# A change to a kernel

A Trainium2 kernel in raw Bass. Each change is traced through the code before it is run; then its result is given, and at the end why.

## The inputs

From the reference program:

~~~python
D_MODEL = 1024
BATCH = 1
SEQ = 512
DEPTH = 2
HEAD_DIM = 64
ROPE_THETA = 10000.0
Q_BLOCK = 128
A_HEADS = 8
A_KV_HEADS = 2
A_WINDOW = 128
B_HEADS = 4
IDX_HEADS = 4
IDX_DIM = 64
IDX_TOPK_MAX = 256
IDX_W_SCALE = (IDX_HEADS * IDX_DIM) ** -0.5
C_HEADS = 4
C_NOPE = 64
C_ROPE = 32
C_V = 64
C_Q_RANK = 256
C_KV_RANK = 128
A_Q = A_HEADS * HEAD_DIM
A_KV = A_KV_HEADS * HEAD_DIM
B_Q = B_HEADS * HEAD_DIM
B_KV = HEAD_DIM
IDX_Q = IDX_HEADS * IDX_DIM
IN_SPLITS = (A_Q, A_KV, A_KV, B_Q, B_KV, B_KV, IDX_Q, IDX_DIM, IDX_HEADS, C_Q_RANK, C_KV_RANK, C_ROPE)
IN_COLS = A_Q + 2 * A_KV + B_Q + 2 * B_KV + IDX_Q + IDX_DIM + IDX_HEADS + C_Q_RANK + C_KV_RANK + C_ROPE
MIX_WIDTH = A_HEADS * HEAD_DIM + B_HEADS * HEAD_DIM + C_HEADS * C_V
N_EXPERTS = 16
N_GROUPS = 4
EXPERTS_PER_GROUP = N_EXPERTS // N_GROUPS
TOP_K = 2
D_EXPERT = 256
DEEPNORM_ALPHA = (2 * DEPTH) ** 0.25
DEEPNORM_BETA = (8 * DEPTH) ** -0.25
LN_EPS = 1e-5
RMS_EPS = 1e-6
N_A_LAYERS = DEPTH // 2
def setup_inputs(seed=0):
    out = dict(first_inputs(seed))
    for name, value in second_inputs(seed + 1).items():
        if name != "x":
            out[name + "_2"] = value
    return out
def setup_inputs(seed=0):
    import zlib
    import numpy as np
    out = dict(_drawn_inputs(seed))
    spreads = {}
    factors = {'attn_sinks': 6.903, 'c_q_norm_g': 8.0, 'c_kv_norm_g': 8.0}
    for name, (base, spread) in spreads.items():
        noise = np.random.default_rng([zlib.crc32(name.encode()), seed]).standard_normal(out[name].shape)
        drawn = base * np.exp(spread * noise) if base else spread * noise
        out[name] = __import__('jax').numpy.asarray(drawn.astype(out[name].dtype))
    for name, factor in factors.items():
        out[name] = (out[name] * factor).astype(out[name].dtype)
    return out
~~~

## The kernel

This version passes the check below. Parts that the changes do not touch are left out, as marked.

~~~python
from contextlib import ExitStack
import numpy as np
import concourse.bass as bass
from concourse import mybir
F32, F32R, I32 = mybir.dt.float32, mybir.dt.float32r, mybir.dt.int32
ALU = mybir.AluOpType
ACT = mybir.ActivationFunctionType
AX = mybir.AxisListType
P, T, D, L = 128, 512, 1024, 2
KD = D // P
NT = T // P
HD = 64
ALPHA = float((2 * L) ** 0.25)
LN_EPS, RMS_EPS = 1e-5, 1e-6
TOPK = 128
E, TOKG = 16, 4
RING = 2
SLOT = 12 * P + 32
GK = 11
MASKED = -1.0e30
CAUSAL = -1.0e38
TAKEN = -3.0e38
J_ROPE, N_ROPE, J_UP, J_OUT, N_JOBS = 6, 11, 17, 18, 18 + 8 + 96
A_ROPE, A_UP, A_OUT, A_ROUTER, A_MOE, N_ACC = 6, 17, 25, 33, 34, 130
J_MOE = J_OUT + 8
UNITS = 64
UNITS_D = 64 * 1
W_FULL, W_KR, W_VA, W_VB, W_UP, W_DOWN = KD * P, KD * 64, KD * P, KD * 68, 12 * P, GK * P
TWO_PI = (6.28125, 0.0019350051879882812, 3.019916050561733e-07)
PI_BELOW = 3.1415925
def build_program(nc, a, out):
    gates_dram = nc.dram_tensor("gates_scratch", (E, T), F32, kind="Internal").ap()
    keys_dram = [nc.dram_tensor(f"keys_scratch_{n}", (P, KD * T), F32R, kind="Internal").ap() for n in ("hi", "lo")]
    with ExitStack() as ctx:
        cursor = [(nc.sbuf_base + 63) // 64 * 64]
        def sb(name, shape, dt=F32):
            size = int(np.prod(shape[1:])) * 4
            t = nc.alloc_sbuf_tensor_at(name, shape, dt, offset=cursor[0])
            cursor[0] += (size + 31) // 32 * 32
            assert cursor[0] <= nc.sbuf_usable_end, name
            return t
        def flat(t):
            return t[:, :, :].rearrange("p k t -> p (k t)")
        def one(ap, i):
            return ap[bass.ds(i, 1)].rearrange("a p n -> (a p) n")
        x = sb("x", [P, KD, T])
        xs_hi, xs_lo = sb("xs_hi", [P, KD, T], F32R), sb("xs_lo", [P, KD, T], F32R)
        stage = sb("w_stage", [P, RING, SLOT])
        w_hi, w_lo = sb("w_hi", [P, RING, SLOT], F32R), sb("w_lo", [P, RING, SLOT], F32R)
        sum1, sum2, sq = sb("sum1", [P, T]), sb("sum2", [P, T]), sb("squares", [P, 2, T])
# ... lines 51 to 53 left out
        pick = sb("pick", [P, 64])
# ... lines 55 to 70 left out
        va, vb, vc = sb("v_a", [P, NT, P]), sb("v_b", [P, NT, 68]), sb("v_c", [P, NT, 256])
        maskb = sb("mask_b", [P, NT, T])
        rl = sb("index_relu", [P, 2, T])
        prob, probt = sb("prob", [P, 4, T]), sb("prob_t", [P, 2, T])
# ... lines 75 to 88 left out
        dcol = sb("d_cols", [P, 2])
        dq, dv = sb("d_heads", [P, 6, T]), sb("d_v", [P, NT, 384])
        mask_d = sb("mask_d", [P, NT, T + 2 * P])
        dprob, dprobt = sb("d_prob", [P, 2, 768]), sb("d_prob_t", [P, 768])
        dm_hi, dm_lo = sb("d_mix_hi", [P, 4, T], F32R), sb("d_mix_lo", [P, 4, T], F32R)
# ... lines 94 to 97 left out
        ps = ctx.enter_context(nc.psum_tensor("ps", [P, 8, T], F32))
        STAT, RB, MB = 2, 3, 4
        sem = lambda name: ctx.enter_context(nc.semaphore(name))
# ... lines 101 to 107 left out
        consts_made = sem("consts_made")
        tile_ready, xs_hi_done, xs_ready = sem("tile_ready"), sem("xs_hi_done"), sem("xs_ready")
        sq_ready, sq_used = sem("squares_ready"), sem("squares_used")
        x_new, x_landed = sem("x_new"), sem("x_landed")
        stat_in, stat_full, rstd_ready, rb_full = sem("stat_in"), sem("stat_full"), sem("rstd_ready"), sem("rb_full")
# ... lines 113 to 134 left out
        JL, AL = N_JOBS // 2, N_ACC // 2
        SECOND = ["ffn0", "pool", "ffn1", "ffn2", "dilated", "ffn3"]
        PAIRS = {"f": 30, "p": 12, "d": 24}
        JS = {n: L * JL + sum(PAIRS[m[0]] for m in SECOND[:i]) for i, n in enumerate(SECOND)}
        AS = {n: L * AL + JS[n] - L * JL for n in SECOND}
        FILL = {"ffn0": 5, "pool": 6, "pool_out": 7, "ffn1": 8, "ffn2": 9, "dilated": 10, "ffn3": 11}
        NORM = {n: 6 + i for i, n in enumerate(
            ["ffn0", "ffn0_out", "pool", "pool_out", "ffn1", "ffn1_out", "ffn2", "ffn2_out",
             "dilated", "dilated_out", "ffn3", "ffn3_out"])}
        SQ = {n: 8 * (i - 6) + 32 for n, i in NORM.items()}
        X_NEW = {"ffn0": None, "pool": 0, "ffn1": 8, "ffn2": 16, "dilated": 24, "ffn3": 32}
        GAIN = {"ffn0": 0, "ffn0_out": 1, "pool": 2, "pool_out": 3, "ffn1": 4, "ffn1_out": 5, "ffn2": 6,
                "ffn2_out": 7, "dilated": 8, "dilated_out": 9, "ffn3": 10, "ffn3_out": 11, "keys": 12}
        COPIES = 12
        def units():
            for t in range(4):
                for h in range(2):
                    for qt in range(NT):
                        r, k0 = slice(64 * h, 64 * h + 64), max(qt - 1, 0)
                        yield dict(q=heads[r, t, qt * P:qt * P + P], keys=[(heads[r, 4, k0 * P:qt * P + P], 0)],
                                   W=(qt - k0 + 1) * P, mask=mask_a[:, (0 if qt else P):2 * P], scale=0.125,
                                   sink=4 * h + t, v=[va[:, b, 64 * h:64 * h + 64] for b in range(k0, qt + 1)],
                                   row=64 * h, tile=t, at=qt * P)
            for h in range(4):
                for qt in range(NT):
                    yield dict(q=qc[0:96, h, qt * P:qt * P + P], keys=[(kc[0:96, h, 0:qt * P + P], 0)],
                               W=(qt + 1) * P, mask=mask_c[:, (3 - qt) * P:T], scale=96 ** -0.5, sink=None,
                               v=[vc[:, b, 64 * h:64 * h + 64] for b in range(qt + 1)],
                               row=64 * (h % 2), tile=6 + h // 2, at=qt * P)
            for h in range(4):
                for qt in range(NT):
                    r = slice(64 * (h % 2), 64 * (h % 2) + 64)
                    yield dict(q=heads[r, 5 + h // 2, qt * P:qt * P + P], keys=[(heads[r, 7, 0:qt * P + P], 0)],
                               W=(qt + 1) * P, mask=maskb[:, qt, 0:(qt + 1) * P], scale=0.125, sink=None,
                               v=[vb[:, b, 0:64] for b in range(qt + 1)],
                               row=64 * (h % 2), tile=4 + h // 2, at=qt * P)
        def units_d():
            for h in range(2):
                r = slice(64 * h, 64 * h + 64)
                for c in range(4):
                    cols = slice(c * P, c * P + P)
                    yield dict(q=[dq[r, g, cols] for g in range(3)],
                               keys=[(dq[r, 3, :], 0), (dq[r, 4, cols], T), (dq[r, 5, cols], T + P)],
                               W=T + 2 * P, mask=c, scale=0.125, sink=None,
                               v=[dv[:, b, 64 * h:64 * h + 64] for b in range(4)]
                                 + [dv[:, c, g * P + 64 * h:g * P + 64 * h + 64] for g in (1, 2)],
                               row=64 * h, at=c * P)
        def by_class(t, ordered=False):
            return t.rearrange("p (c i) -> p c i", c=4) if ordered else t.rearrange("p (i c) -> p c i", c=4)
        def norm_tile(m):
            return (tmp, rot)[m // 2 % 2][:, m % 2, :]
        UN, UD = list(units()), list(units_d())
        IX = [(qt, h) for qt in range(1, NT) for h in range(4)]
        DEEP = dict(ring=4, scores=3, exps=2, mix=1, o_hi=2, o_lo=3, banks=(2, 3, 0, 1))
        WIDE = dict(ring=2, scores=2, exps=1, mix=0, o_hi=1, o_lo=1, banks=(2, 4))
        waited = sem("waited")
        def hold(eng, sem_, value):
            eng.wait_ge(sem_, value)
            eng.sem_inc(waited, 1)
        block = ctx.enter_context(nc.Block())
        @block.sync
        def _(sp):
            def load(jp, s, n, src):
                sp.wait_ge(w_split, 2 * jp + s + 1)
                sp.dma_start(stage[:, s, 0:n], src).then_inc(w_landed[s], 16)
# ... lines 200 to 234 left out
            for name in SECOND:
                j = JS[name]
                if name[0] == "f":
                    n = int(name[3])
                    for g in range(2):
                        first = 1 if n + g == 0 else 0
                        with sp.Fori(first, GK) as i:
                            for s in range(2):
                                load(j + 15 * g + i, s, W_FULL, one(a["f_gu"], n * 44 + g * 22 + s + 2 * i))
# ... lines 244 to 258 left out
                        load(j, s, W_FULL, a["d_qk"][s])
                    def pair(p):
                        with sp.Fori(1, 3) as i:
                            for s in range(2):
                                load(j + p * 5 + i, s, W_FULL, one(a["d_qk"], p * 6 + 2 * i + s))
                        with sp.Fori(0, 2) as i:
                            for s in range(2):
                                load(j + p * 5 + 3 + i, s, KD * 96, one(a["d_v"], p * 4 + 2 * i + s))
                    with sp.Fori(0, 3) as p:
                        pair(p)
                        for s in range(2):
                            load(j + p * 5 + 5, s, W_FULL, one(a["d_qk"], p * 6 + 6 + s))
                    pair(3)
                    with sp.Fori(0, 4) as i:
                        for s in range(2):
                            load(j + 20 + i, s, 4 * P, one(a["d_out"], 2 * i + s))
            for m in range(0, KD, 2):
                sp.wait_ge(y_final, m + 2)
                sp.dma_start(out[:, m * T:(m + 2) * T], x[:, m:m + 2, :].rearrange("p k t -> p (k t)")).then_inc(out_stored, 16)
            sp.wait_ge(out_stored, 64)
        @block.gpsimd
        def _(pool):
            nc.gpsimd.memset(ones[:, :], 1.0).then_inc(consts_made, 1)
            nc.gpsimd.memset(pick[:, :], 0.0)
            pool.drain()
            for i in range(8):
                nc.gpsimd.memset(pick[:, 9 * i:9 * i + 1], 1.0).then_inc(consts_made, 1)
            with pool.Fori(0, L) as l:
                hold(pool, kr_ready, l + 1)
                for h in range(4):
                    nc.gpsimd.tensor_copy(kc[64:96, h, :], krope[64:96, :]).then_inc(kr_copied, 1)
                hold(pool, gt_copied, l + 1)
                pool.dma_start(gates_dram, gates_t[:, :]).then_inc(gates_stored, 16)
                hold(pool, gates_stored, l * 16 + 16)
                with pool.Fori(0, E) as e:
                    hold(pool, gb_used, l * E + e + 1)
                    pool.dma_start(gb[:, :].rearrange("p (a t) -> p a t", a=1), gates_dram[bass.ds(e, 1), :].partition_broadcast(P)).then_inc(gb_landed, 16)
            hold(pool, place_free, L + 1)
            pool.dma_start(dcol[:, :], a["dcol"]).then_inc(pos_landed, 16)
            pool.dma_start(sum1[:, :].bitcast(I32).rearrange("p (a t) -> p a t", a=1), a["pos"].partition_broadcast(P)).then_inc(pos_landed, 16)
            hold(pool, hk_split, KD)
            for t, d in ((hs_hi, keys_dram[0]), (hs_lo, keys_dram[1])):
                pool.dma_start(d, t[:, GK - KD:GK, :].rearrange("p k t -> p (k t)")).then_inc(hk_stored, 16)
            hold(pool, hk_stored, 32)
            hold(pool, acc_full, 2 * (AS["ffn2"] + 30))
            for t, d in ((ks_hi, keys_dram[0]), (ks_lo, keys_dram[1])):
                pool.dma_start(flat(t), d).then_inc(hk_landed, 16)
            hold(pool, place_free, L + 3)
            pool.dma_start(flat(mask_d), a["mask_d"]).then_inc(mask_landed, 16)
        @block.tensor
        def _(pe):
            def three(o, lh, ll, rh, rl_, start, stop):
                pe.matmul(o, lh, rh, start=start, stop=False)
                pe.matmul(o, lh, rl_, start=False, stop=False)
                return pe.matmul(o, ll, rh, start=False, stop=stop)
            def begin(jp, s, ap, b):
                pe.wait_ge(w_split, 2 * jp + s + 1 + RING)
                pe.wait_ge(acc_free[b], ap + 1)
            def job(jp, s, ap, b, hi, lo, K=KD, M=P, waits=None, before=None):
                begin(jp, s, ap, b)
                for k in range(K):
                    if before is not None:
                        before(k)
                    if waits is not None:
                        pe.wait_ge(waits[0], waits[1] + k + 1)
                    last = three(ps[0:M, b, :], w_hi[:, s, k * M:k * M + M], w_lo[:, s, k * M:k * M + M],
                                 hi[:, k, :], lo[:, k, :], k == 0, k == K - 1)
                last.then_inc(acc_full, 1)
            def turn(n, b, N, bank):
                pe.wait_ge(v_evacuated, n + 1)
                for t in range(NT):
                    last = pe.transpose(ps[:, bank, t * N:t * N + N], rot[0:N, b, t * P:t * P + P], ident[0:N, 0:N])
                last.then_inc(v_turned, 1)
            def stats(n, tables):
                pe.wait_ge(stat_in, n + 1)
                for i, t in enumerate(tables):
                    for q in range(NT):
                        last = pe.matmul(ps[:, STAT, 4 * i + q:4 * i + q + 1], t[:, q * P:q * P + P], ones[:, 0:1],
                                         start=True, stop=True)
                last.then_inc(stat_full, 1)
            def add_stats(n0, m, values=None):
                pe.wait_ge(sq_ready, n0 + m + 1)
                for q in range(NT):
                    at = slice(q * P, q * P + P)
                    if values is not None:
                        pe.matmul(ps[:, STAT, 0:8], values[:, m, at], pick[:, 8 * q + 32:8 * q + 40],
                                  start=m == 0 and q == 0, stop=False)
                    last = pe.matmul(ps[:, STAT, 0:8], sq[:, m % 2, at], pick[:, 8 * q:8 * q + 8],
                                     start=m == 0 and q == 0 and values is None, stop=m == KD - 1 and q == NT - 1)
                last.then_inc(sq_used, 1)
            def with_stats(n0, tile_job, values=None):
                for m in range(KD + 2):
                    if m < KD:
                        tile_job(m)
                    if m >= 2:
                        add_stats(n0, m - 2, values)
            def spread(n, banks):
                pe.wait_ge(rstd_ready, n + 1)
                for i, b in enumerate(banks):
                    for q in range(NT):
                        last = pe.matmul(ps[:, b, q * P:q * P + P],
                                         small[:, 4 * i + q:4 * i + q + 1].to_broadcast([P, P]), ident[:, :],
                                         start=True, stop=True)
                last.then_inc(rb_full, 1)
            def scores(un, n, F):
                b = F["banks"][n % len(F["banks"])]
                q = un["q"] if isinstance(un["q"], list) else [un["q"]]
                for i, (k, at) in enumerate(un["keys"]):
                    w = k.shape[-1]
                    last = pe.matmul(ps[:, b + at // T, at % T:at % T + w], q[i], k, start=True, stop=True)
                last.then_inc(s_full, 1)
            def transposes(un, n, c0, probs, bank, ring):
                pe.wait_ge(p_norm, c0 + n + 1)
                for i in range(un["W"] // P):
                    last = pe.transpose(ps[:, bank + i // 4, (i % 4) * P:(i % 4) * P + P], probs[:, n % ring, i * P:i * P + P],
                                        ident[:, :])
                last.then_inc(pt_full, 1)
            def mix(un, n, c0, probs_t, o):
                pe.wait_ge(pt_copied, c0 + n + 1)
                if n >= 2:
                    pe.wait_ge(o_split, c0 + n - 1)
                nb = un["W"] // P
                for i in range(nb):
                    last = pe.matmul(o, un["v"][i], probs_t[:, i * P:i * P + P], start=(i == 0), stop=(i == nb - 1))
                last.then_inc(o_full, 1)
            def attend(U, c0, F, probs, t_bank, probs_t, o_of):
                N = len(U)
                for n in range(F["scores"]):
                    scores(U[n], n, F)
                for n in range(N + F["mix"]):
                    ahead = n + F["scores"]
                    if ahead < N and F is DEEP:
                        if ahead >= 4:
                            pe.wait_ge(masked, c0 + ahead - 3)
                        scores(U[ahead], ahead, F)
                    if n < N:
                        transposes(U[n], n, c0, probs, t_bank(n), F["ring"])
                    if ahead < N and F is WIDE:
                        scores(U[ahead], ahead, F)
                    m = n - F["mix"]
# ... lines 399 to 402 left out
            with pe.Fori(0, L) as l:
                j, c = l * JL, l * AL
                for i in range(4):
                    job(j + i // 2, i % 2, c + i // 2, i % 2, xs_hi, xs_lo, M=64 if i == 3 else P,
                        waits=(xs_ready, l * 16) if i == 0 else None)
                job(j + 2, 0, c + 2, 0, xs_hi, xs_lo)
                job(j + 2, 1, c + 2, 1, xs_hi, xs_lo, M=68)
                turn(2 * l, 0, P, 5)
                turn(2 * l + 1, 1, 68, 6)
                stats(l, [sum2, sum1])
                with pe.Fori(0, 5) as i:
                    for s in range(2):
                        job(j + 3 + i, s, c + 3 + i, s, xs_hi, xs_lo)
                spread(3 * l, [RB, MB])
                job(j + 8, 0, c + 8, 0, xs_hi, xs_lo)
                pe.wait_ge(w_split, 2 * (j + 8) + 2 + RING)
                for i in range(4):
# ... lines 420 to 441 left out
                for n, (qt, h) in enumerate(IX):
                    if n >= 2:
                        pe.wait_ge(ix_relu, l * len(IX) + n - 1)
                    r = slice(64 * (h % 2), 64 * (h % 2) + 64)
                    pe.matmul(ps[:, 2 + n % 2, 0:(qt + 1) * P], heads[r, 8 + h // 2, qt * P:qt * P + P],
                              heads[r, 10, 0:(qt + 1) * P], start=True, stop=True).then_inc(ix_full, 1)
# ... lines 448 to 452 left out
                attend(UN, u0_, DEEP, prob, lambda n: 4 + n % 2, lambda n: probt[:, n % 2, :],
                       lambda un, n: ps[un["row"]:un["row"] + 64, 6 + n % 2, 0:P])
                hold(pe, o_split, u0_ + UNITS)
                with_stats(l * 16, lambda m: job(j + 9 + m // 2, m % 2, c + 12 + (m + 1) // 2, 1 - m % 2, xs_hi, xs_lo), x)
                spread(3 * l + 1, [RB, MB])
                pe.wait_ge(wr_ready, 1)
                pe.wait_ge(acc_free[1], c + 17)
                for k in range(KD):
                    pe.wait_ge(xs_ready, l * 16 + 8 + k + 1)
                    last = three(ps[0:E, 1, :], wr_hi[:, k * E:k * E + E], wr_lo[:, k * E:k * E + E],
                                 xs_hi[:, k, :], xs_lo[:, k, :], k == 0, k == KD - 1)
                last.then_inc(acc_full, 1)
                hold(pe, logits_copied, l + 1)
                for t in range(NT):
                    last = pe.transpose(ps[:, STAT, t * E:t * E + E], gates_t[:, t * P:t * P + P], ident[0:E, 0:E])
                last.then_inc(logits_full, 1)
                jm, cm = j + J_MOE // 2, c + A_MOE // 2
                def gate_up(q, i):
                    for s in range(2):
                        job(jm + q * 12 + i, s, cm + q * 12 + i, s, xs_hi, xs_lo)
                gate_up(0, 0)
                pe.wait_ge(gates_ready, l + 1)
                for t in range(NT):
                    last = pe.transpose(ps[0:E, STAT, t * P:t * P + P], rt[:, 0, t * E:t * E + E], ident[:, :])
                last.then_inc(gt_full, 1)
                with pe.Fori(0, 3) as q:
                    with pe.Fori(1, 8) as i:
                        gate_up(q, i)
                    with pe.Fori(0, 4) as i:
                        for s in range(2):
                            job(jm + q * 12 + 8 + i, s, cm + q * 12 + 8 + i, s, hs_hi, hs_lo,
                                waits=(h_ready, l * 32 + q * 8) if s == 0 else None)
                    gate_up(q + 1, 0)
                with pe.Fori(1, 8) as i:
                    gate_up(3, i)
                with_stats(l * 16 + 8, lambda m: job(jm + 44 + m // 2, m % 2, cm + 44 + m // 2, m % 2, hs_hi, hs_lo,
                                                     waits=(h_ready, l * 32 + 24) if m == 0 else None), y)
                spread(3 * l + 2, [RB, MB])
            def first_jobs(name, j, c):
                job(j, 0, c, 0, xs_hi, xs_lo, waits=(xs_ready, FILL[name] * 8), before=lambda k: add_stats(SQ[name], k))
                job(j, 1, c, 1, xs_hi, xs_lo, before=lambda k: spread(NORM[name], [RB]) if k == 4 else None)
            def dense(name):
                j, c, n = JS[name], AS[name], int(name[3])
                first_jobs(name, j, c)
                for g in range(2):
                    with pe.Fori(1 - g, GK) as i:
                        for s in range(2):
                            job(j + 15 * g + i, s, c + 15 * g + i, s, xs_hi, xs_lo)
                    h_tiles = (h_ready, 64 + n * 22 + g * GK)
                    if g == 0:
                        with pe.Fori(0, 4) as i:
                            for s in range(2):
                                job(j + 11 + i, s, c + 11 + i, s, hs_hi, hs_lo, K=GK, waits=h_tiles if s == 0 else None)
                with_stats(SQ[name + "_out"],
                           lambda m: job(j + 26 + m // 2, m % 2, c + 26 + m // 2, m % 2, hs_hi, hs_lo, K=GK,
                                         waits=h_tiles if m == 0 else None))
                spread(NORM[name + "_out"], [RB])
            def pooling():
                j, c = JS["pool"], AS["pool"]
                first_jobs("pool", j, c)
                with pe.Fori(1, 4) as i:
                    for s in range(2):
                        job(j + i, s, c + i, s, xs_hi, xs_lo)
                for g in range(4):
                    pe.wait_ge(k_ready, 2 * g + 2)
                    for s in range(2):
                        job(j + 4 + g, s, c + 4 + g, s, po_hi[:, 2 * g:2 * g + 2, :], po_lo[:, 2 * g:2 * g + 2, :], K=2)
                with_stats(SQ["pool_out"], lambda m: job(j + 8 + m // 2, m % 2, c + 8 + m // 2, m % 2, xs_hi, xs_lo,
                                                         waits=(xs_ready, FILL["pool_out"] * 8) if m == 0 else None))
                spread(NORM["pool_out"], [RB])
            def dilated():
                j, c = JS["dilated"], AS["dilated"]
                def pair(p, first):
                    jp, cp = j + p * 5, c + p * 5
                    pe.wait_ge(o_split, L * UNITS + p * 8)
                    for i in range(6):
                        if first and i < 2:
                            if i == 0:
                                first_jobs("dilated", j, c)
                            continue
                        hi, lo = (xs_hi, xs_lo) if i < 3 else (ks_hi, ks_lo)
                        if i == 3:
                            pe.wait_ge(hk_landed, 32)
                        job(jp + i // 2, i % 2, cp + i // 2, i % 2, hi, lo)
                    for i in range(4):
                        job(jp + 3 + i // 2, i % 2, cp + 3 + i // 2, i % 2, ks_hi, ks_lo, M=96)
                        if i >= 1:
                            if i == 3:
# ... lines 541 to 550 left out
                with pe.Fori(1, 4) as p:
                    pair(p, False)
                pe.wait_ge(o_split, L * UNITS + 32)
                with_stats(SQ["dilated_out"],
                           lambda m: job(j + 20 + m // 2, m % 2, c + 20 + m // 2, m % 2, dm_hi, dm_lo, K=4))
                spread(NORM["dilated_out"], [RB])
            dense("ffn0")
            pooling()
            dense("ffn1")
            dense("ffn2")
            dilated()
            dense("ffn3")
        @block.scalar
        def _(act):
            copy = lambda o, i: nc.scalar.activation(o, i, ACT.Copy)
            def split(jp, s, n, free_at=None):
                act.wait_ge(w_landed[s], 16 * jp + 16)
                if free_at is not None:
                    act.wait_ge(acc_full, free_at)
                copy(w_hi[:, s, 0:n], stage[:, s, 0:n]).then_inc(w_hi_done, 1)
            def square(n, s, t):
                act.wait_ge(sq_used, n + 1)
                nc.scalar.activation(sq[:, s:s + 1, :], t, ACT.Square).then_inc(sq_ready, 1)
            def take_x(name):
                for m in range(KD):
                    if X_NEW[name] is not None:
                        act.wait_ge(x_new, X_NEW[name] + m + 1)
                    t, hi = x[:, m, :], xs_hi[:, m, :]
                    if name == "dilated":
                        t, hi = by_class(t), by_class(hi, True)
                    nc.scalar.activation(hi, t, ACT.Identity, scale=ngain[:, GAIN[name], m:m + 1]).then_inc(xs_hi_done, 1)
                    square(SQ[name] + m, m % 2, x[:, m:m + 1, :])
            def layer_norm(f, g):
                for m in range(KD):
                    act.wait_ge(tile_ready, 8 * f + m + 1)
                    for o in (x[:, m, :], xs_hi[:, m, :]):
                        last = nc.scalar.activation(o, norm_tile(m), ACT.Identity, bias=lng[:, g + 1, m:m + 1],
                                                    scale=lng[:, g, m:m + 1])
                    last.then_inc(xs_hi_done, 1)
            def rotate(c2, b, full):
                act.wait_ge(acc_full, c2 + 1)
                for h in range(4):
                    last = copy(rot[32 * h:32 * h + 32, b, :], ps[32 * (h ^ 1):32 * (h ^ 1) + 32, b, :])
                last.then_inc(rot_ready, 1)
            def exps(un, n, c0, probs, ring):
                b = n % ring
                act.wait_ge(masked, c0 + n + 1)
                if un["sink"] is not None:
                    nc.scalar.activation(col[:, b, 2:3], nsink[:, un["sink"]:un["sink"] + 1], ACT.Exp,
                                         bias=col[:, b, 0:1], scale=-1.0)
                nc.scalar.activation(probs[:, b, 0:un["W"]], probs[:, b, 0:un["W"]], ACT.Exp, bias=col[:, b, 0:1],
                                     scale=-1.0, accum_out=col[:, b, 1:2]).then_inc(p_exp, 1)
            def attend(U, c0, F, probs, probs_t, t_bank, o_of, hi_of):
                N = len(U)
                for n in range(F["exps"]):
                    exps(U[n], n, c0, probs, F["ring"])
                for n in range(N + F["o_hi"]):
                    if n + F["exps"] < N:
                        exps(U[n + F["exps"]], n + F["exps"], c0, probs, F["ring"])
                    if n < N:
                        W = U[n]["W"]
# ... lines 612 to 621 left out
            def silu_pair(jp, ap, n, s0, s1, scaled=None):
                split(jp + 1, 0, s0, 2 * ap + 1)
                if scaled is not None:
                    act.wait_ge(gate_scaled, scaled + 1)
                    nc.scalar.activation(sg[:, :], tmp[:, 0, :], ACT.Silu).then_inc(sg_ready, 1)
                else:
                    act.wait_ge(sg_used, n + 1)
                    nc.scalar.activation(sg[:, :], ps[:, 0, :], ACT.Silu).then_inc(sg_ready, 1)
                    act.drain().then_inc(acc_free[0], 1)
                split(jp + 1, 1, s1, 2 * ap + 2)
            def down_squares(n0, j1, c1, n_w, n_next, Y=y):
                with act.Fori(0, 3) as i:
                    for s in range(2):
                        split(j1 + i, s, n_w, 2 * (c1 + i) + s + 1)
                        act.wait_ge(acc_free[s], c1 + 2 + i)
                        square(n0 + 2 * i + s, s, Y[:, bass.ds(2 * i + s, 1), :])
                if n_next is not None:
                    split(j1 + 3, 0, n_next, 2 * (c1 + 3) + 1)
                for s in range(2):
                    act.wait_ge(acc_free[s], c1 + 5)
                    square(n0 + 6 + s, s, Y[:, 6 + s:7 + s, :])
                if n_next is not None:
                    split(j1 + 3, 1, n_next, 2 * (c1 + 3) + 2)
            act.wait_ge(x_landed, 16)
            for m in range(KD):
                copy(xs_hi[:, m, :], x[:, m, :]).then_inc(xs_hi_done, 1)
            split(0, 0, W_FULL)
            split(0, 1, W_FULL)
            act.wait_ge(const_landed, 144)
            copy(wr_hi[:, :], wr[:, :]).then_inc(wr_hi_done, 1)
            with act.Fori(0, L) as l:
# ... lines 653 to 666 left out
                for s, N, o in ((0, P, va), (1, 68, vb)):
                    act.wait_ge(v_turned, 2 * l + s + 1)
                    copy(flat(o), ps[:, 5 + s, 0:NT * N]).then_inc(act_copied, 1)
                with act.Fori(0, 4) as i:
                    for s in range(2):
# ... lines 672 to 700 left out
                attend(UN, l * UNITS, DEEP, prob, lambda n: probt[:, n % 2, :], lambda n: 4 + n % 2,
                       lambda un, n: ps[un["row"]:un["row"] + 64, 6 + n % 2, 0:P],
                       lambda un: xs_hi[un["row"]:un["row"] + 64, un["tile"], un["at"]:un["at"] + P])
                for m in range(KD):
                    split(j + 10 + m // 2, m % 2, W_FULL, 2 * (c + 12) + m + 2)
# ... lines 706 to 711 left out
                act.wait_ge(logits_full, l + 1)
                nc.scalar.activation(rt[:, 1, :], ps[:, STAT, 0:NT * E], ACT.Tanh, scale=0.5).then_inc(r_tanh, 1)
                act.wait_ge(gt_full, l + 1)
                copy(gates_t[:, :], ps[0:E, STAT, :]).then_inc(gt_copied, 1)
                act.preload_act_table(ACT.Silu)
                jm, cm = j + J_MOE // 2, c + A_MOE // 2
                def gate_up(q):
                    with act.Fori(0, 8) as i:
                        silu_pair(jm + q * 12 + i, cm + q * 12 + i, l * 32 + q * 8 + i, W_FULL, W_FULL)
# ... lines 721 to 727 left out
                layer_norm(2 * l + 2, 2)
            def dense(name, last=False):
                j, c, n = JS[name], AS[name], int(name[3])
                take_x(name)
                if name == "ffn0":
                    for i in range(2):
                        act.wait_ge(tab_in, i + 1)
                        nc.scalar.activation(dtab[:, i, :], dtab[:, i, :], ACT.Sin).then_inc(tab_done, 1)
                if name == "ffn2":
                    for m in range(KD):
                        act.wait_ge(hk_ready, m + 1)
                        copy(by_class(hs_hi[:, GK - KD + m, :], True), by_class(y[:, m, :])).then_inc(hk_hi_done, 1)
                act.preload_act_table(ACT.Silu)
                for g in range(2):
                    jg, c_g, n_g = j + 15 * g, c + 15 * g, 64 + 22 * n + GK * g
                    with act.Fori(0, GK - 1) as i:
                        silu_pair(jg + i, c_g + i, n_g + i, W_FULL, W_FULL, n_g - 64 + i)
                    silu_pair(jg + 10, c_g + 10, n_g + 10, W_DOWN, W_DOWN, n_g - 64 + 10)
                    if g == 0:
                        with act.Fori(0, 3) as i:
                            for s in range(2):
                                split(jg + 12 + i, s, W_DOWN, 2 * (c_g + 11 + i) + s + 1)
                        for s in range(2):
                            split(jg + 15, s, W_FULL, 2 * (c_g + 14) + s + 1)
                down_squares(SQ[name + "_out"], j + 27, c + 26, W_DOWN, None if last else W_FULL)
            dense("ffn0")
            j, c = JS["pool"], AS["pool"]
            take_x("pool")
# ... lines 756 to 760 left out
            for m in range(8):
                n_w = 2 * P if m < 6 else W_FULL
                split(j + 5 + m // 2, m % 2, n_w, 2 * c + 8 + m + 1)
                act.wait_ge(tile_ready, 8 * (1 + 2 * L) + m + 1)
                copy(xs_hi[:, m, :], tmp[:, m % 2, :]).then_inc(xs_hi_done, 1)
            down_squares(SQ["pool_out"], j + 9, c + 8, W_FULL, W_FULL)
            dense("ffn1")
            dense("ffn2")
            j, c = JS["dilated"], AS["dilated"]
            take_x("dilated")
            act.preload_act_table(ACT.Exp)
            with act.Fori(0, 4) as p:
# ... lines 773 to 786 left out
                attend(UD, L * UNITS + p * 8, WIDE, dprob, lambda n: dprobt[:, :], lambda n: 6,
                       lambda un, n: ps[un["row"]:un["row"] + 64, n % 2, 0:P],
                       lambda un: dm_hi[un["row"]:un["row"] + 64, bass.ds(p, 1), un["at"]:un["at"] + P])
            down_squares(SQ["dilated_out"], j + 21, c + 20, 4 * P, W_FULL, yd)
            dense("ffn3", last=True)
        @block.vector
        def _(v):
            V = nc.vector
            tt, ts, stt = V.tensor_tensor, V.tensor_scalar, V.scalar_tensor_tensor
            def split(jp, s, n):
                v.wait_ge(w_hi_done, 2 * jp + s + 1)
                tt(w_lo[:, s, 0:n], stage[:, s, 0:n], w_hi[:, s, 0:n].bitcast(F32), ALU.subtract).then_inc(w_split, 1)
            def norm_columns(n, kind, n0, half=False):
                if kind == "c":
                    v.drain().then_inc(stat_in, 1)
                    v.wait_ge(stat_full, n0 + 1)
                else:
                    v.wait_ge(sq_used, n0 + KD + 2)
                r, mean, var, t = small[:, 0:8], small[:, 8:12], small[:, 16:24], small[:, 24:32]
                w = 8 if kind == "c" else 4
# ... lines 807 to 836 left out
                v.drain().then_inc(rstd_ready, 1)
            def norm(n, kind, n0, half=False, meanwhile=None):
                norm_columns(n, kind, n0, half)
                if meanwhile is not None:
                    meanwhile()
                hold(v, rb_full, n + 1)
            def layer_norm(n, f, src, n0, meanwhile=None):
                norm(n, "ln", n0, meanwhile=meanwhile)
                for i in range(KD + 3):
                    if i < KD:
                        tt(norm_tile(i), src[:, i, :], ps[:, RB, :], ALU.mult)
                    if 1 <= i <= KD:
                        tt(norm_tile(i - 1), norm_tile(i - 1), ps[:, MB, :], ALU.add).then_inc(tile_ready, 1)
                    if i >= 3:
                        m = i - 3
                        v.wait_ge(xs_hi_done, 8 * f + m + 1)
                        tt(xs_lo[:, m, :], x[:, m, :], xs_hi[:, m, :].bitcast(F32), ALU.subtract).then_inc(xs_ready, 1)
                    v.drain()
            def rope(a2, r, b, dst, cos, sin):
                v.wait_ge(acc_full, a2 + 1)
                v.wait_ge(rot_ready, r + 1)
                tt(dst, ps[:, b:b + 1, :], cos, ALU.mult)
                tt(tmp[:, b:b + 1, :], rot[:, b:b + 1, :], sin, ALU.mult).then_inc(acc_free[b], 1)
                v.drain()
                tt(dst, dst, tmp[:, b:b + 1, :], ALU.add).then_inc(heads_ready, 1)
            def mask_scores(un, n, c0, F, probs):
                b, W, bank = n % F["ring"], un["W"], F["banks"][n % len(F["banks"])]
                if n >= F["ring"]:
                    v.wait_ge(pt_full, c0 + n - F["ring"] + 1)
                hold(v, s_full, c0 + n + 1)
                src = ps[:, bank, 0:W] if F is DEEP else ps[:, bank:bank + 2, :].rearrange("p b t -> p (b t)")[:, 0:W]
                m = un["mask"] if F is DEEP else mask_d[:, un["mask"], :]
                init = 3.0e38 if un["sink"] is None else nsink[:, un["sink"]:un["sink"] + 1]
                V.tensor_tensor_reduce(probs[:, b, 0:W], src, m, -un["scale"], init, ALU.add, ALU.min,
                                       col[:, b, 0:1]).then_inc(masked, 1)
            def attend(U, c0, F, probs, o_of, hi_of, lo_of, between=None):
                N = len(U)
                def low(m):
                    if 0 <= m < N:
                        v.wait_ge(o_hi_done, c0 + m + 1)
                        tt(lo_of(U[m]), o_of(U[m], m), hi_of(U[m]).bitcast(F32), ALU.subtract).then_inc(o_split, 1)
                for n in range(F["exps"]):
                    mask_scores(U[n], n, c0, F, probs)
                for n in range(N + F["o_lo"]):
# ... lines 881 to 894 left out
                    if n < N:
                        W = U[n]["W"]
# ... lines 897 to 900 left out
            def out_tile(ap, s, m, Y, add):
                v.wait_ge(acc_full, 2 * ap + s + 1)
                ym = Y[:, bass.ds(m, 1), :]
                if add:
                    tt(ym, ym, ps[:, s:s + 1, :], ALU.add).then_inc(acc_free[s], 1)
                else:
                    ts(ym, ps[:, s:s + 1, :], 1.0, None, ALU.mult).then_inc(acc_free[s], 1)
            def out_tiles(j1, c1, n_w, more, Y, add, tile=None):
                tile = tile or out_tile
                with v.Fori(0, 3) as i:
                    for s in range(2):
                        split(j1 + i, s, n_w)
                        tile(c1 + i, s, 2 * i + s, Y, add)
                if more:
                    split(j1 + 3, 0, W_FULL)
                for s in range(2):
                    tile(c1 + 3, s, 6 + s, Y, add)
            def router():
# ... lines 919 to 958 left out
                tt(rt[:, 0, :].rearrange("p (t e) -> p t e", e=E), rt[:, 6, :].rearrange("p (t e) -> p t e", e=E),
                   inv.unsqueeze(2).to_broadcast([P, NT, E]), ALU.mult).then_inc(gates_ready, 1)
            def scale_gate(ap):
                v.wait_ge(acc_full, 2 * ap + 1)
                tt(tmp[:, 0, :], ps[:, 0, :], rstd[:, :], ALU.mult).then_inc(acc_free[0], 1)
                v.drain().then_inc(gate_scaled, 1)
            def hidden(ap, n, k, gate=None, last_of_gate=False, scaled=False):
                v.drain()
                if scaled:
# ... lines 968 to 994 left out
            for m in range(KD):
                v.wait_ge(xs_hi_done, m + 1)
                tt(xs_lo[:, m, :], x[:, m, :], xs_hi[:, m, :].bitcast(F32), ALU.subtract).then_inc(xs_ready, 1)
            split(0, 0, W_FULL)
            split(0, 1, W_FULL)
# ... lines 1000 to 1002 left out
            with v.Fori(0, L) as l:
# ... lines 1004 to 1062 left out
                B_MASKED = 48 - DEEP["exps"]
# ... lines 1064 to 1091 left out
                def experts(q):
                    with v.Fori(0, 4) as e:
                        for f in range(2):
                            for s in range(2):
                                split(jm + q * 12 + 1 + 2 * e + f, s, W_FULL)
                            hidden(cm + q * 12 + 2 * e + f, l * 32 + q * 8 + 2 * e + f, 2 * e + f,
                                   gate=(l * 16 + q * 4 + e) * 16 + 16, last_of_gate=(f == 1))
# ... lines 1099 to 1108 left out
            def low_part(name, m):
                v.wait_ge(xs_hi_done, 8 * FILL[name] + m + 1)
                t, hi, lo = x[:, m, :], xs_hi[:, m, :].bitcast(F32), xs_lo[:, m, :]
                if name == "dilated":
                    t, hi, lo = by_class(t), by_class(hi, True), by_class(lo, True)
                stt(lo, t, ngain[:, GAIN[name], m:m + 1], hi, ALU.mult, ALU.subtract).then_inc(xs_ready, 1)
            def statistics(name):
                norm(NORM[name], "rms", SQ[name])
                V.tensor_copy(rstd[:, :], ps[:, RB, :])
                v.drain()
            def residual(name, t, half, meanwhile, after):
                norm(NORM[name], "rms", SQ[name], half, meanwhile)
                for m in range(KD + (3 if after else 1)):
                    if m < KD:
                        stt(tmp[:, m % 2, :], t[:, m, :], ngain[:, GAIN[name], m:m + 1], ps[:, RB, :], ALU.mult, ALU.mult)
                    if 1 <= m <= KD:
                        tt(x[:, m - 1, :], x[:, m - 1, :], tmp[:, (m - 1) % 2, :], ALU.add).then_inc(x_new if after else y_final, 1)
                    if after and m >= 3:
                        low_part(after, m - 3)
                    v.drain()
                if after:
                    statistics(after)
            def dense(name, after, last=False):
                j, c, n = JS[name], AS[name], int(name[3])
                for g in range(2):
                    jg, c_g = j + 15 * g, c + 15 * g
                    n_g = 64 + 22 * n + GK * g
                    def gate_up(i0, i1):
                        with v.Fori(i0, i1) as i:
                            split(jg + 1 + i, 0, W_FULL)
                            scale_gate(c_g + i)
                            split(jg + 1 + i, 1, W_FULL)
                            hidden(c_g + i, n_g + i, i, scaled=True)
                    if name == "ffn0" and g == 0:
                        angles()
                    if name == "ffn2" and g == 0:
                        keys_input()
                        gate_up(0, GK - KD)
                        v.wait_ge(hk_stored, 32)
                        gate_up(GK - KD, GK - 1)
                    else:
                        gate_up(0, GK - 1)
                    split(jg + GK, 0, W_DOWN)
                    scale_gate(c_g + GK - 1)
                    split(jg + GK, 1, W_DOWN)
                    hidden(c_g + GK - 1, n_g + GK - 1, GK - 1, scaled=True)
                    if name == "ffn0" and g == 0:
                        v.wait_ge(tab_done, 2)
                        ts(dtab[:, 1, :], dtab[:, 1, :], dcol[:, 1:2], None, ALU.mult)
                    out_tiles(jg + 12, c_g + GK, W_DOWN, not (last and g == 1), y, g == 1)
                    if g == 0:
                        split(jg + 15, 1, W_FULL)
                if name == "ffn0":
                    v.drain().then_inc(place_free, 1)
                residual(name + "_out", y, True, None if last else lambda: split(j + 30, 1, W_FULL), after)
# ... lines 1164 to 1185 left out
            def keys_input():
                for m in range(KD):
                    stt(y[:, m, :], x[:, m, :], ngain[:, GAIN["keys"], m:m + 1], ps[:, RB, :], ALU.mult, ALU.mult).then_inc(hk_ready, 1)
                for m in range(KD):
                    v.wait_ge(hk_hi_done, m + 1)
                    k = GK - KD + m
                    tt(by_class(hs_lo[:, k, :], True), by_class(y[:, m, :]), by_class(hs_hi[:, k, :], True).bitcast(F32),
                       ALU.subtract).then_inc(hk_split, 1)
# ... lines 1194 to 1226 left out
            for m in range(KD):
# ... lines 1228 to 1230 left out
                ts(tmp[:, m % 2, :], ps[:, m % 2, :], pgain[:, m:m + 1], None, ALU.mult).then_inc(tile_ready, 1)
                v.wait_ge(xs_hi_done, 8 * FILL["pool_out"] + m + 1)
                v.sem_inc(acc_free[m % 2], 1)
                tt(xs_lo[:, m, :], tmp[:, m % 2, :], xs_hi[:, m, :].bitcast(F32), ALU.subtract).then_inc(xs_ready, 1)
            out_tiles(j + 9, c + 8, W_FULL, True, y, False)
            residual("pool_out", y, False, lambda: split(j + 12, 1, W_FULL), "ffn1")
# ... lines 1237 to 1260 left out
            def back_in_order(ap, s, m, Y, add):
                v.wait_ge(acc_full, 2 * ap + s + 1)
                ts(Y[:, bass.ds(m, 1), :].rearrange("p a (i c) -> p a c i", c=4),
                   ps[:, s:s + 1, :].rearrange("p a (c i) -> p a c i", c=4), 1.0, None, ALU.mult).then_inc(acc_free[s], 1)
# ... lines 1265 to 1267 left out
def tiles(w):
    k = w.shape[0] // P
    return w.reshape(k, P, -1).transpose(1, 0, 2).reshape(P, -1)
def columns(w):
    return np.stack([tiles(w[:, i:i + P]) for i in range(0, w.shape[1], P)])
def rope_rows(rows, dim, positions):
    inv = (1.0 / (np.float32(10000.0) ** (np.arange(0, dim, 2, dtype=np.float32) / dim))).astype(np.float32)
    return positions.astype(np.float32)[None, :] * inv[rows][:, None]
# ... lines 1276 to 1306 left out
def lay_out(i):
# ... lines 1308 to 1341 left out
    F = i["ffn_w_gate_2"].shape[-1]
# ... lines 1343 to 1357 left out
def kernel(**inputs):
    import concourse.bacc as bacc
    from concourse.bass_utils import run_bass_kernel_spmd
    nc = bacc.Bacc("TRN2", target_bir_lowering=False, num_devices=1)
    arrays = lay_out({n: np.asarray(v) for n, v in inputs.items()})
    args = {n: nc.dram_tensor(f"in_{n}", v.shape, mybir.dt.from_np(v.dtype), kind="ExternalInput").ap()
            for n, v in arrays.items()}
    out = nc.dram_tensor("out_hT", (P, KD * T), F32, kind="ExternalOutput").ap()
    build_program(nc, args, out)
    r = run_bass_kernel_spmd(nc, [{f"in_{n}": v for n, v in arrays.items()}], core_ids=[0])
    got = np.asarray(r.results[0]["out_hT"])
    return got.reshape(P, KD, T).transpose(2, 1, 0).reshape(1, T, D)
~~~

## The check

Each version is built for the chip and then run in the instruction-level simulator with its race detector on. The run must end, and the outputs must be finite and agree with the reference within bounds. A version can fail by a data race, a semaphore race, a deadlock, NaN or inf, wrong values, a read of memory that it has not written, or a refusal by the build. The simulator fills memory that was never written with NaN and refuses most reads of bytes that still belong to an earlier tile. The race detector takes semaphore waits and drains, with what follows from them, as order. Queue order serves between TensorE's matmuls and transposes, except in the row-tile case below; on another engine it does not order a compute instruction's write after an earlier compute instruction's read, whatever the distance. It also counts as data races, when nothing orders them, two engines on one PSUM bank and 32-partition quadrant, reads included; two matmuls from different row tiles of one tiling mode into one bank and quadrant; and two Pool instructions in which different Q7 cores both read or both write the same 16 partitions, the cores being counted from each operand's start partition. A wait on an engine's compute instruction covers its earlier compute instructions. Most reads of SBUF or PSUM bytes last written under another tensor's name are refused, padding included.

## Change 1, to the kernel above

~~~diff
--- before.py
+++ after.py
@@ -283,28 +283,45 @@
             pool.drain()
             for i in range(8):
                 nc.gpsimd.memset(pick[:, 9 * i:9 * i + 1], 1.0).then_inc(consts_made, 1)
+            sums = lambda o, t, first: (nc.gpsimd.tensor_copy(o, t) if first else nc.gpsimd.tensor_tensor(o, o, t, ALU.add))
+            def add_up(n0, values=None):
+                for m in range(KD - 2):
+                    hold(pool, sq_ready, n0 + m + 1)
+                    if values is not None:
+                        sums(sum1[:, :], values[:, m, :], m == 0)
+                    sums(sum2[:, :], sq[:, m % 2, :], m == 0)
+                    pool.drain().then_inc(sq_used, 1)
             with pool.Fori(0, L) as l:
                 hold(pool, kr_ready, l + 1)
                 for h in range(4):
                     nc.gpsimd.tensor_copy(kc[64:96, h, :], krope[64:96, :]).then_inc(kr_copied, 1)
+                add_up(l * 16, x)
                 hold(pool, gt_copied, l + 1)
                 pool.dma_start(gates_dram, gates_t[:, :]).then_inc(gates_stored, 16)
                 hold(pool, gates_stored, l * 16 + 16)
                 with pool.Fori(0, E) as e:
                     hold(pool, gb_used, l * E + e + 1)
                     pool.dma_start(gb[:, :].rearrange("p (a t) -> p a t", a=1), gates_dram[bass.ds(e, 1), :].partition_broadcast(P)).then_inc(gb_landed, 16)
+                add_up(l * 16 + 8, y)
+            add_up(SQ["ffn0"])
             hold(pool, place_free, L + 1)
             pool.dma_start(dcol[:, :], a["dcol"]).then_inc(pos_landed, 16)
             pool.dma_start(sum1[:, :].bitcast(I32).rearrange("p (a t) -> p a t", a=1), a["pos"].partition_broadcast(P)).then_inc(pos_landed, 16)
+            for name in ("ffn0_out", "pool", "pool_out", "ffn1", "ffn1_out", "ffn2"):
+                add_up(SQ[name])
             hold(pool, hk_split, KD)
             for t, d in ((hs_hi, keys_dram[0]), (hs_lo, keys_dram[1])):
                 pool.dma_start(d, t[:, GK - KD:GK, :].rearrange("p k t -> p (k t)")).then_inc(hk_stored, 16)
             hold(pool, hk_stored, 32)
+            add_up(SQ["ffn2_out"])
             hold(pool, acc_full, 2 * (AS["ffn2"] + 30))
             for t, d in ((ks_hi, keys_dram[0]), (ks_lo, keys_dram[1])):
                 pool.dma_start(flat(t), d).then_inc(hk_landed, 16)
+            add_up(SQ["dilated"])
             hold(pool, place_free, L + 3)
             pool.dma_start(flat(mask_d), a["mask_d"]).then_inc(mask_landed, 16)
+            for name in ("dilated_out", "ffn3", "ffn3_out"):
+                add_up(SQ[name])
         @block.tensor
         def _(pe):
             def three(o, lh, ll, rh, rl_, start, stop):
@@ -336,22 +353,26 @@
                         last = pe.matmul(ps[:, STAT, 4 * i + q:4 * i + q + 1], t[:, q * P:q * P + P], ones[:, 0:1],
                                          start=True, stop=True)
                 last.then_inc(stat_full, 1)
-            def add_stats(n0, m, values=None):
-                pe.wait_ge(sq_ready, n0 + m + 1)
-                for q in range(NT):
-                    at = slice(q * P, q * P + P)
-                    if values is not None:
-                        pe.matmul(ps[:, STAT, 0:8], values[:, m, at], pick[:, 8 * q + 32:8 * q + 40],
-                                  start=m == 0 and q == 0, stop=False)
-                    last = pe.matmul(ps[:, STAT, 0:8], sq[:, m % 2, at], pick[:, 8 * q:8 * q + 8],
-                                     start=m == 0 and q == 0 and values is None, stop=m == KD - 1 and q == NT - 1)
-                last.then_inc(sq_used, 1)
+            def norm_sums(n0, values=None):
+                for m in (None, KD - 2, KD - 1):
+                    if m is None:
+                        pe.wait_ge(sq_used, n0 + KD)
+                    else:
+                        pe.wait_ge(sq_ready, n0 + m + 1)
+                    for q in range(NT):
+                        at = slice(q * P, q * P + P)
+                        if values is not None:
+                            pe.matmul(ps[:, STAT, 0:8], sum1[:, at] if m is None else values[:, m, at],
+                                      pick[:, 8 * q + 32:8 * q + 40], start=m is None and q == 0, stop=False)
+                        last = pe.matmul(ps[:, STAT, 0:8], sum2[:, at] if m is None else sq[:, m % 2, at],
+                                         pick[:, 8 * q:8 * q + 8], start=m is None and q == 0 and values is None,
+                                         stop=m == KD - 1 and q == NT - 1)
+                    if m is not None:
+                        last.then_inc(sq_used, 1)
             def with_stats(n0, tile_job, values=None):
-                for m in range(KD + 2):
-                    if m < KD:
-                        tile_job(m)
-                    if m >= 2:
-                        add_stats(n0, m - 2, values)
+                for m in range(KD):
+                    tile_job(m)
+                norm_sums(n0, values)
             def spread(n, banks):
                 pe.wait_ge(rstd_ready, n + 1)
                 for i, b in enumerate(banks):
@@ -489,7 +510,7 @@
                                                      waits=(h_ready, l * 32 + 24) if m == 0 else None), y)
                 spread(3 * l + 2, [RB, MB])
             def first_jobs(name, j, c):
-                job(j, 0, c, 0, xs_hi, xs_lo, waits=(xs_ready, FILL[name] * 8), before=lambda k: add_stats(SQ[name], k))
+                job(j, 0, c, 0, xs_hi, xs_lo, waits=(xs_ready, FILL[name] * 8), before=lambda k: norm_sums(SQ[name]) if k == KD - 1 else None)
                 job(j, 1, c, 1, xs_hi, xs_lo, before=lambda k: spread(NORM[name], [RB]) if k == 4 else None)
             def dense(name):
                 j, c, n = JS[name], AS[name], int(name[3])
~~~

### Trace

1. The hunks in order.
- Pool hunk: adds `sums` and `add_up(n0, values)`. `add_up` takes tiles m=0..5, holds on `sq_ready`, accumulates `values[:, m, :]` in `sum1` and `sq[:, m % 2, :]` in `sum2`, then drains with an increment of `sq_used`. It is called at l*16 with `x`, at l*16+8 with `y`, and for twelve later norms, around the existing holds and DMAs.
- Tensor hunk: `add_stats` becomes `norm_sums`, which waits `sq_used >= n0+KD`, multiplies `sum1`/`sum2` into bank STAT (2), then tiles 6 and 7, with two increments of `sq_used`. `with_stats` runs all eight jobs first.
- `first_jobs`: the sums run only at k == 7 of the first job.

2. Counts of `sq_used`. `norm_columns` waits `n0 + KD + 2` and `square` waits `n + 1`, so the printed numbers imply two opening increments (their line is left out). Norm n0 opens at n0+2. Pool adds 6, giving n0+8. The PE waits n0+KD = n0+8, then its m=6 gives n0+9 and m=7 gives n0+10, which is what vector waits for. With n0=0: squares 0 and 1 pass at 2; square 2 needs 3 (pool m=0); square 5 needs 6 (pool m=3); square 6 needs 7 (pool m=4, the last reader of slot 0); square 7 needs 8 (pool m=5, slot 1). The next norm's square 8 needs 9 (PE m=6, slot 0) and square 9 needs 10 (PE m=7). Every slot reuse waits for its right reader.

3. Two engines now increment `sq_used`. Can a wait be met by the wrong one? PE increments follow `pe.wait_ge(sq_used, n0 + KD)`, so they come after pool's six. Could pool's first increment of the next norm precede PE m=7? It follows `sq_ready >= n0'+1`, posted by scalar. Before that square, scalar waited `x_new`, `tile_ready` or `acc_free`, all from vector after its wait at n0+10. For ffn0, where `X_NEW` is None, `layer_norm(2 * l + 2, 2)` on scalar waited `tile_ready` first. The increments form one chain.

4. Lifetime of `sum1`/`sum2`. Is `sum2` overwritten while the PE still reads it? Pool's m=0 copy holds on `sq_ready`, whose square waited for n0+9, the PE's m=6 increment. The `m is None` matmuls are earlier on the PE, and a wait on an instruction covers its earlier ones.

5. Other users of these tiles. `stats(l, [sum2, sum1])` reads what an earlier part of the layer placed there. Vector waits `stat_full` in kind "c" long before `out_tile`, and pool's write at l*16 hangs on `acc_free` from vector through scalar. In layer 1 vector refills them after having waited n0+10. The pool DMA of `pos` writes `sum1`: pool's own writes are drained, and the PE's read in norm L*16-8 is ordered by `add_up(SQ["ffn0"])`, just before, through scalar's `tile_ready` wait. After that `values` is None everywhere, so pool never touches `sum1` again and the positions stay for `angles`. `angles` itself is left out; its place in dense ffn0 is after `statistics` of ffn0 and before the squares of ffn0_out, so a use of `sum2` there would not meet a live sum.

6. Pool read-after-write. Iteration m reads `sum2` written in m-1; between them stand `pool.drain()` and a hold. Between Pool's compute instructions the check takes only waits and drains, with what follows from them, as order, so the drain matters. All sum operands start at partition 0, with equal core-to-partition maps. The neighbour `tensor_copy(kc[64:96...])` starts at 64, where another core may be counted for partitions 64-95. Is it ordered with the first sum? `kr_copied` guards `kc` for the PE's scores (the wait is not printed), those lead to the out projection and the squares, and pool holds on `sq_ready`. In the other direction, the drain in `add_up` separates layer 0's sums from layer 1's copies. This closes except for that unseen wait, which the reads of `kc` already require.

7. Reads of `x` and `y` by pool. Tile m is written by vector, then `acc_free`, then scalar's square, then `sq_ready`: ordered. The next writers of `x` are scalar's `layer_norm` activations, after `tile_ready`, after vector's n0+10, after the PE's n0+8, after pool's drain. `y` follows the same chain.

8. Deadlock through pool's program order. Layer: `kr_ready`, copies, sums at l*16, `gt_copied`, sixteen `gb` loads, sums at l*16+8. The router follows norm l*16; the `y` squares follow all experts. The sixteenth load waits only for the release of the fifteenth. Later: ffn0, then the place hold and `pos`; `angles` comes in dense ffn0, after that norm. Then ffn0_out, pool, pool_out, ffn1, ffn1_out and ffn2 precede `hk_split`, and `keys_input` comes after ffn2's norm. Vector waits `hk_stored` before the hidden tiles from `GK - KD` on, and pool stores before taking ffn2_out. `acc_full` at `AS["ffn2"]+30` needs the eight jobs, which no longer stand behind sums on the PE; pool's own sums for ffn2_out come before this hold. The `hk_landed` load comes before the dilated sums, and `mask_d` after them; first_jobs needs neither. All twelve names of `NORM` appear once, in order. The increments of `place_free` at L+1 and L+3 are left out, but nothing printed makes them need a later norm.

9. PE side of `with_stats`. Job 2 waits `w_split` and `acc_free`. Scalar's next split may sit behind square 2, which waits for pool m=0; pool waits only for `sq_ready`. No link leads back to the PE's `norm_sums` of this norm until vector waits for its m=6, 7 at n0+10. In `first_jobs` the PE stalls at k=7 for n0+8 while scalar finishes `take_x`; scalar needs pool and `x_new`, and vector's `low_part` needs scalar. None needs the open job to finish.

10. PSUM. `start` is set once, at `m is None and q == 0`, on the first matmul issued (values if present). It writes all 8 columns of bank 2, and later ones add. Column selection by `pick` is unchanged: `sq` goes to q, values to 4+q. The job group open around it in `first_jobs` is in bank 0, so bit clearing does not reach it. Is bank 2 still read by another engine? Attention ends with a hold on `o_split`, router reads precede `gates_ready` or `gt_copied`, and the previous norm's read precedes `rstd_ready`, which `spread` waited. The sums now run later than before, never earlier.

11. Removed waits: the PE's `sq_ready` for m=0..5. Did they cover anything else? Jobs still have `w_split`, `acc_free`, `xs_ready` or `h_ready`, and the sums for 0..5 are covered by `sq_used`. Nothing is uncovered.

12. Legality and values. Pool's copy and fp32 add touch SBUF only; `sum1[:, at]` is a [128,128] fp32 stationary like the old one. A copy and five fp32 adds, then a ones-product, give the same sums to rounding. The first touch of each sum is a copy, so no unwritten bytes are read.

13. Weighing. No fault was found in the printed lines. The riskiest new access is pool's overwrite of `sum2` at m=0 against the PE's earlier read, closed by `act.wait_ge(sq_used, n + 1)` ahead of `sq_ready`. Remaining doubt lies in unseen uses of `sum1`/`sum2` and in where `place_free` is raised. The forecast is a pass.

Verdict before the run: it passes the check (chance of passing: 84 in 100).

### Result

The version failed with a data race.

~~~text
RaceCondition: Single-core race (core 0)
WRITE(xs_hi_50) without proper synchronization with prior op READ(xs_hi_50) which is DVE instruction #1871, but this WRITE is only synchronized with DVE instructions through #1870.
Prior Instruction I-12863 : DVE TensorTensor wait:S[xs_hi_done]>=R[DVE_tmp_12860] out=[dt.float32r@xs_lo_51_set+2560:[[4096, 128], [1, 512]]] in=[dt.float32@x_49_set+2560:[[4096, 128], [1, 512]], dt.float32@xs_hi_50_set+2560:[[4096, 128], [1, 512]]] op=AluOpType.subtract  update:S[xs_ready]++1
Current Instruction I-9445 : ACT Activation out=[dt.float32r@xs_hi_50_set+2560:[[4096, 128], [1, 512]]] in=[dt.float32@x_49_set+2560:[[4096, 128], [1, 512]], 0, dt.float32@ngain_65_set+5:[[104, 128], [1, 1]], 0] func=ActivationFunctionType.Identity  update:S[xs_hi_done]++1
~~~

## Trying a fix

The message names ACT's write of tile 5 of xs_hi (offset 2560) in take_x("ffn0"): ngain+5 is GAIN 0, and X_NEW is None. The read, DVE #1871, is the last layer_norm's xs_lo subtract of tile 5. At i = 8, tile 7's tile_ready add precedes that subtract, so ACT's tile_ready wait reaches only #1870; tiles 6 and 7 are equally open. Formerly square 4 waited for add_stats(2), which followed PE's xs_ready wait for low_part tile 1, after the whole layer_norm. Pool's increments in add_up carry no such wait, and norm_sums at KD - 1 removed PE's. ACT needs its own wait for all forty low parts, 8 * FILL["ffn0"], before the writes. Inside take_x one line covers all three tiles; other names have x_new.

~~~diff
--- before.py
+++ after.py
@@ -594,4 +594,6 @@
                 nc.scalar.activation(sq[:, s:s + 1, :], t, ACT.Square).then_inc(sq_ready, 1)
             def take_x(name):
+                if X_NEW[name] is None:
+                    act.wait_ge(xs_ready, 8 * FILL[name])
                 for m in range(KD):
                     if X_NEW[name] is not None:
~~~

The initial fill and four layer norms raise xs_ready to exactly 40, so the wait covers every earlier subtract. The next increment, low_part("ffn0", 0), waits for xs_hi_done from ACT after this wait, so the semaphore does not race. Vector's last subtracts need only layer_norm activations ACT has already issued, so no cycle forms. The remaining risk is a second lost order in the later dense, pooling or dilated parts, where left-out lines matter; a pass is likely. Chance of passing: 86 in 100.

The patched version passed the check.

The run confirms that the race is gone and no second fault showed; the patched version was not run on a chip. It cures the fault and keeps the whole change. The wait stands ahead of tile 0, so it also holds tiles 0 to 4, whose reads the `tile_ready` wait already covered. "norm_sums at KD - 1 removed PE's" is too broad: PE's `xs_ready` waits stay in `job`, and its two remaining increments follow all of them but the last, but those come too late for squares 2 to 7. The vector engine's calls of `layer_norm`, and its `low_part` calls for ffn0, are among the left-out lines; that the count is exactly 40 rests on the printed waits at `l * 16` and on `FILL`.

## Why change 1 failed

The check's own rule decides: only waits and drains, with what follows from them, order two engines, and a wait on an instruction covers nothing issued after it. Before the change the protection was inherited through `sq_used`.

On a chip the order is missing too. The printed readers suggest no harm: a late read spoils only that `xs_lo` tile, which `low_part` rewrites before the PE's waits from 41 up.

The trace in hindsight. Step 11 went wrong: "Nothing is uncovered." It listed the removed PE waits and asked only what they gave the PE's own jobs and sums. What scalar inherited through `sq_used` was assumed to be unchanged. In `job`, `before(k)` stands ahead of `pe.wait_ge(waits[0], waits[1] + k + 1)`, so from k=1 on the old `add_stats` carried `xs_ready`. Pool's `hold(pool, sq_ready, n0 + m + 1)` brings scalar nothing new from vector.

Step 3 did notice that `X_NEW` is None for ffn0 and closed it with "waited `tile_ready` first". That holds for the semaphore chain it was testing, but the same gap was not carried over to `xs_hi`.

Step 7 checked later writers of `x` and `y` only; no step checked scalar's rewrite of `xs_hi` against vector's reads. Step 13's riskiest access was thus the wrong one.

To carry over. When increments of a semaphore move to another engine, list what the old incrementing engine had waited for beforehand, and check each waiter's later reads and writes for an order that came only through it. Start where the waiter has no direct wait of its own, as with the None entry here.
